# A change to a kernel

A Trainium2 kernel in raw Bass. Each change is traced through the code before it is run; then its result is given, and at the end why.

## The inputs

From the reference program:

~~~python
D_MODEL = 1024
BATCH = 1
SEQ = 256
DEPTH = 2
HEAD_DIM = 64
BLOCK = 128
A_HEADS = 8
A_KV_HEADS = 2
WINDOW = 128
B_HEADS = 8
FOX_BIAS_INIT = 3.0
C_HEADS = 8
IDX_HEADS = 4
IDX_DIM = 64
DSA_TOPK_MAX = 256
D_HEADS = 8
MLA_Q_RANK = 256
MLA_KV_RANK = 128
MLA_NOPE = 64
MLA_ROPE = 32
MLA_V = 64
ROPE_THETA = 10000.0
N_EXPERTS = 16
N_GROUPS = 4
EXPERTS_PER_GROUP = N_EXPERTS // N_GROUPS
TOPK_GROUPS = 1
TOPK_EXPERTS = 2
D_FF_EXPERT = 512
LN_EPS = 1e-5
RMS_EPS = 1e-6
ALPHA = (2 * DEPTH) ** 0.25
BETA = (8 * DEPTH) ** -0.25
N_EVEN = (DEPTH + 1) // 2
N_ODD = DEPTH // 2
MIX_WIDTH = A_HEADS * HEAD_DIM + B_HEADS * HEAD_DIM
EVEN_SIZES = (A_HEADS * HEAD_DIM, A_KV_HEADS * HEAD_DIM, A_KV_HEADS * HEAD_DIM,
              B_HEADS * HEAD_DIM, B_HEADS * HEAD_DIM, B_HEADS * HEAD_DIM, B_HEADS)
EVEN_VALUE_SLOTS = (2, 5)
ODD_VALUE_SLOTS = (2,)
N_SUB = 3
HALF_STEP = 0.5
D_FF = 2816
CONV_WIDTH = 4
EPS = 1e-6
LRU_WIDTH = D_MODEL
LRU_HEADS = 8
LRU_C = 8.0
def setup_inputs(seed=0):
    out = dict(first_inputs(seed))
    for name, value in second_inputs(seed + 1).items():
        if name != "x":
            out[name + "_2"] = value
    return out
def setup_inputs(seed=0):
    import zlib
    import numpy as np
    out = dict(_drawn_inputs(seed))
    spreads = {}
    factors = {'even_b_f': 40.008,
     'even_sinks': 2.713,
     'odd_q_norm': 8.0,
     'odd_kv_norm': 8.0,
     'lru_ba_2': 8.0,
     'lru_bx_2': 8.0,
     'ssd_conv_b_2': 3.327,
     'ssd_d_2': 3.231,
     'mlstm_conv_b_2': 2.97,
     'mlstm_norm_g_2': 2.886,
     'mlstm_skip_2': 4.309}
    for name, (base, spread) in spreads.items():
        noise = np.random.default_rng([zlib.crc32(name.encode()), seed]).standard_normal(out[name].shape)
        drawn = base * np.exp(spread * noise) if base else spread * noise
        out[name] = jnp.asarray(drawn.astype(out[name].dtype))
    for name, factor in factors.items():
        out[name] = (out[name] * factor).astype(out[name].dtype)
    return out
~~~

## The kernel

This version passes the check below. Parts that the changes do not touch are left out, as marked.

~~~python
from contextlib import ExitStack
import numpy as np
import concourse.bass as bass
from concourse import mybir
ALU = mybir.AluOpType
ACT = mybir.ActivationFunctionType
F32 = mybir.dt.float32
F32R = mybir.dt.float32r
AX = mybir.AxisListType
P = 128
T = 256
TT = T // P
D = 1024
KD = D // P
# ... lines 15 to 21 left out
NE, DFE = 16, 512
# ... lines 23 to 26 left out
AW = D
MOD_TURNS = {"moe0": 0, "moe1": 3, "ffn00": 6, "ffn01": 10, "ffn10": 14}
MOD_SUBS = {"moe1": (0,), "ffn00": (1, 2), "ffn01": (3,), "ffn10": (4,), "mlstm": (5,)}
LAST_TURN = {"moe0": 2, "moe1": 5, "ffn00": 9, "ffn01": 13, "ffn10": 17}
DENSE = 4
PACK = 8
# ... lines 33 to 38 stand in the diff
    return [m for m, x in enumerate(MOD_POINTS) if x == (i, at)]
N_UNIT = 2 * DENSE + NE - DENSE
def moe_pieces():
# ... lines 42 to 49 left out
PIECE_AT = {x: p for p, x in enumerate(MOE_PIECES)}
# ... lines 51 to 56 left out
PC = 256
# ... lines 58 to 65 left out
        self.name, self.kind, self.n, self.u, self.cb, self.ub, self.v2, self.me = name, kind, n, u, cb, ub, v2, me
# ... lines 67 to 69 left out
        self.pieces, self.used, self.n_proj, self.before = [], [], 0, None
# ... lines 71 to 137 left out
def make_plan(a):
    items, plan = [], []
    def project(r, w, spans=None, pc=PC):
        src = w.rearrange("(k p) n -> p k n", p=P)
        for lo, hi in spans or [(lo, min(lo + PW, w.shape[1])) for lo in range(0, w.shape[1], PW)]:
# ... lines 143 to 145 left out
        r.n_proj = len(r.pieces)
    def by_tile(r):
# ... lines 148 to 150 left out
        for p in range(4, r.n_proj):
            q = p + 1 if r.quarter[p] is None else p
            r.after_tile.setdefault(r.frees[q], []).append(p)
        r.frees += [whole[-3], whole[-1]]
    def output(r, w):
        src = w.rearrange("(k p) n -> p k n", p=P)
        for k in range(0, w.shape[0] // P, 4):
            r.pieces += [(len(items), D, k2, D, 2) for k2 in (0, 2)]
            items.append([(a0 * D, (a1 - a0, D), src[:, k + a0:k + a1, :]) for a0, a1 in ((0, 2), (2, 3), (3, 4))])
    u = chunks = units = v2 = moes = steps = splits = norms = used = pieces = 0
    for name in STAGES:
        r = Stage(name=name, kind=name.rstrip("01"), n=len(items), u=u, cb=chunks, ub=units, v2=v2, me=moes)
        r.wb, r.pb, r.sb = used, pieces, splits
# ... lines 164 to 197 stand in the diff
                used += 1
                r.forget_used = used
            used += -(-r.pieces[p][3] // P) if name in ("hyb", "mlstm") and p < r.n_proj else 1
            r.used.append(used)
# ... lines 202 to 207 left out
        plan.append(r)
    work = [r for r in plan if r.kind != "mod"]
    for r, after in zip(work, work[1:]):
        after.before = r
    for r, after in zip(plan, plan[1:]):
        r.scaled_by_pool = r.kind in ("even", "moe", "odd") and after.kind in ("even", "moe", "odd")
    return items, plan, v2
def program(nc, a, out):
    items, plan, v2_end = make_plan(a)
    with ExitStack() as ctx:
        sems = {}
        def S(name):
            if name not in sems:
                sems[name] = ctx.enter_context(nc.semaphore(name))
            return sems[name]
        def sb(name, shape, dt=F32):
# ... lines 224 to 227 left out
        XT = sb("XT", [P, KD, T])
# ... lines 229 to 246 left out
        WGH, WGL = (sb(n, [P, 2, 2 * KD * P], F32R) for n in ("WGH", "WGL"))
        WTH, WTL = (sb(n, [P, KD * 16], F32R) for n in ("WTH", "WTL"))
        XTB = sb("XTB", [P, 2, KD, T], F32R)
        XTH, XTL = XTB[:, 0, :, :], XTB[:, 1, :, :]
        with nc.sbuf_tensor("AR", [P, NAR], F32) as AR:
            pass
        WDH, WDL = (sb(n, [P, 2, D], F32R) for n in ("WDH", "WDL"))
        W3H, W3L = (sb(n, [P, PIECE], F32R) for n in ("W3H", "W3L"))
        HTH, HTL = (sb(n, [P, 2, 512], F32R) for n in ("HTH", "HTL"))
# ... lines 256 to 260 left out
        PS = ctx.enter_context(nc.psum_tensor("PS", [P, 8, 512], F32))
# ... lines 262 to 346 left out
        ZH = carve(4096, 8, T)
# ... lines 348 to 365 left out
        ZM = carve(4144, 16, T)
# ... lines 367 to 375 left out
        SPX = [XN[0:4, 1, i * T:(i + 1) * T] for i in range(4)] + [EM[0:4, 0:T], PM[0:4, 0:T]]
# ... lines 377 to 416 left out
        TILE_OF = {r.name: [(p, j) for p in range(r.n_proj) for j in range(-(-r.pieces[p][3] // P))]
# ... lines 418 to 435 left out
        def piece(r, p):
            n, width, c, w, k = r.pieces[p]
            b = (p + len(r.pieces)) % 2
            if k == KD:
                raw = ring[:, n % SLOTS, 0:KD * width].rearrange("p (k w) -> p k w", k=KD)[:, :, c:c + w]
            else:
                raw = ring[:, n % SLOTS, 0:4 * D].rearrange("p (k w) -> p k w", k=4)[:, c:c + k, :]
            if not r.quarter or p >= r.n_proj:
                flats = [W[:, b, :] for W in (WGH, WGL)]
            elif r.quarter[p] is None:
                flats = [WTH, WTL]
            else:
                half, at = r.quarter[p] // 2, r.quarter[p] % 2 * KD * P
                flats = [W[:, half, at:at + KD * P] for W in (WGH, WGL)]
            hi, lo = (W[:, 0:k * w].rearrange("p (k w) -> p k w", k=k) for W in flats)
            return raw, hi, lo
# ... lines 452 to 456 left out
        def expert_piece(r, p):
            s = p % 6
            raw = ring[:, (r.n + s // 3) % SLOTS, (s % 3) * PIECE:(s % 3 + 1) * PIECE]
            hi, lo = ((WGH[:, 0, :], WGL[:, 0, :]), (WGH[:, 1, :], WGL[:, 1, :]),
# ... lines 461 to 481 left out
        def packed_pair(i):
            x0 = ((i - PACK) // 2 % 2) * P
            src = PS[:, 6:8, :].rearrange("p b (k e s) -> p e (b k) s", k=4, e=2)
# ... lines 485 to 488 left out
        def _(sp):
# ... lines 490 to 505 left out
            def experts(r):
# ... lines 507 to 510 left out
                for p, (i, what, h) in enumerate(MOE_PIECES):
# ... lines 512 to 520 left out
                    if what == "down":
                        src = w_down[e].rearrange("a (c p) n -> p (a c) n", p=P)[:, 2 * h:2 * h + 2, :]
                    else:
                        src = (w_up if what == "up" else w_gate)[e].rearrange("a (k p) n -> p (a k) n", p=P)
                        src = src[:, 4 * h:4 * h + 4, :]
# ... lines 526 to 558 left out
        def _(pool):
            def ld(dst, src, name):
                pool.dma_start(dst, src, allow_slow_non_contiguous=True).then_inc(S(name), 16)
# ... lines 562 to 568 left out
            for name, (at, n) in ROWS.items():
                shape = a[name].shape
                names = "abcde"[:len(shape)]
                src = a[name].rearrange(f"{' '.join(names)} -> ({' '.join(names)})").rearrange("(r c) -> r c", c=P)
# ... lines 573 to 617 left out
            for n, r in enumerate(plan):
# ... lines 619 to 624 left out
                if r.name == "odd":
                    if r.n:
                        pool.wait_ge(S("w_used"), r.wb)
                    ld(WUQ, a["odd_w_uq"][0].rearrange("(k p) n -> p k n", p=P), "late_load")
                    ld(WUKV, a["odd_w_ukv"][0], "late_load")
                if r.name == "hyb":
                    if r.n:
                        pool.wait_ge(S("w_used"), r.wb)
# ... lines 633 to 644 left out
                if r.scaled_by_pool:
                    pool.wait_ge(S("ln_load"), 32 * (r.ln + 1))
                    pool.wait_ge(S("xt_ps"), 4 * (plan[n + 1].u + 1))
# ... lines 648 to 654 stand in the diff
                    pool.wait_ge(S("scaled"), TT * (r.ln + 1))
                    for t in range(TT):
# ... lines 657 to 668 left out
                if r.name == "mlstm":
                    pool.wait_ge(S("w_used"), r.wb)
                    pool.wait_ge(S("xt_ps"), 4 * (r.u + 1))
                    pool.wait_ge(S("later_load"), 16 * N_LATER)
                    for h in range(4):
                        if h == 2:
                            pool.wait_ge(S("row_ps"), r.v2 + 1)
# ... lines 676 to 684 left out
            if FINAL:
                if plan[-1].ln:
                    pool.wait_ge(S("x_ready"), plan[-1].ln)
# ... lines 688 to 691 left out
        def _(pe):
# ... lines 693 to 700 left out
            def trn(u, src):
                if u == 0:
                    pe.wait_ge(S("con_load"), 16)
                for t in range(TT):
                    pe.wait_ge(S(f"xn{t}"), u + 1)
                    for j in range(4):
                        for i in range(2):
                            ins = nc.tensor.transpose(PS[:, 4 + j, i * T + t * P:i * T + (t + 1) * P],
                                                      src[:, t, (2 * j + i) * P:(2 * j + i + 1) * P], ID)
                        if t == TT - 1:
                            ins.then_inc(S("xt_ps"), 1)
            def keep_warm(bank, n):
                for _ in range(n):
# ... lines 714 to 720 stand in the diff
                _, hi, lo = piece(r, p)
                last = p == len(r.pieces) - 1
                by_k = [(k, t) for k in range(2) for t in range(TT)]
                for k, t in sorted(by_k, key=lambda x: x[1]) if last else by_k:
                    if last and k == 0 and t == 1:
                        ins.then_inc(S("y0"), 1)
                    for q, (x_, w_) in enumerate(((XTH, hi), (XTH, lo), (XTL, hi))):
                        for h in range(2):
                            ins = mm(PSY[:, t, 512 * h:512 * h + 512], x_[:, k0 + k, t * P:(t + 1) * P],
                                     w_[:, k, 512 * h:512 * h + 512], start=p == r.n_proj and k == 0 and q == 0,
                                     stop=last and k == 1 and q == 2, skip_group_check=True)
                ins.then_inc(S("w_used"), 1)
            def project(r, evac):
                for p in range(r.n_proj):
                    w, i, c0 = r.pieces[p][3], p // 3, PC * (p % 3)
# ... lines 736 to 740 left out
                        pe.wait_ge(S("forget"), 1)
                    if c0 == 0 and i >= 2:
# ... lines 743 to 757 stand in the diff
                if j == 0:
                    pe.wait_ge(S("piece_lo"), r.pb + p + 1)
                if f >= banks:
# ... lines 761 to 768 stand in the diff
                ins.then_inc(S("w_used"), 1)
            def attention(r, units):
                groups = GROUPS[r.name]
                first = {i: g for g, (_, i) in enumerate(groups)}
# ... lines 773 to 835 left out
            def forget_gates(r):
# ... lines 837 to 840 left out
                ins.then_inc(S("w_used"), 1)
            def even(r):
                trn(r.u, X)
                pe.wait_ge(S("xt"), 8 * (r.u + 1))
# ... lines 845 to 849 left out
                pe.wait_ge(S("xt"), 8 * (r.u + 2))
                out_rows(r)
            def odd(r):
                trn(r.u, X)
                pe.wait_ge(S("xt"), 8 * (r.u + 1))
# ... lines 855 to 898 left out
                pe.wait_ge(S("xt"), 8 * (r.u + 2))
                out_rows(r)
            def hidden_layer(r, beside):
                turn = MOD_TURNS.get(r.name)
                def gate_up(j):
                    pe.wait_ge(S("lo_gu"), r.cb + j + 1)
# ... lines 905 to 918 stand in the diff
                    pe.wait_ge(S("hidden"), r.cb + j + 1)
                def rows(j, t, terms):
                    last = not exists(r, j, 1)
                    b = j % 2
                    for q in terms:
                        h_, w_ = ((HTH, WDH), (HTH, WDL), (HTL, WDH))[q]
                        for h in range(2):
                            ins = mm(PSY[:, t, 512 * h:512 * h + 512], h_[:, b, t * P:(t + 1) * P],
                                     w_[:, b, 512 * h:512 * h + 512], start=j == 0 and q == 0,
                                     stop=last and q == 2, skip_group_check=True)
                    return ins
                def down(j):
                    ready(j)
                    rows(j, 0, (0, 1, 2))
                    rows(j, 1, (0, 1, 2)).then_inc(S("w_used"), 1)
                def last_downs(j):
# ... lines 935 to 939 left out
                    rows(j, 1, (1, 2)).then_inc(S("w_used"), 1)
                    rows(j + 1, 1, (0, 1, 2)).then_inc(S("w_used"), 1)
                gate_up(0)
                beside()
                for j in range(CH * r.items):
                    if exists(r, j, 1):
                        gate_up(j + 1)
                    if turn is not None and j % 5 == 4 and j < 15:
                        if j == 4:
                            pe.wait_ge(S("row"), r.v2 + 1)
# ... lines 950 to 971 left out
            def gate_row(r):
                pe.wait_ge(S("diag"), r.v2 + 1)
                for j in range(2):
                    ins = mm(PS[:, 6 + j, :], ONES[:, 0:P],
                             DG[:, 4 * j:4 * j + 4, :].rearrange("p k d -> p (k d)"), start=True, stop=True)
                ins.then_inc(S("row_ps"), 1)
            def moe(r):
                base, units, picks = N_PIECE * r.me, N_UNIT * r.me, (NE - DENSE) * r.me
# ... lines 980 to 1013 left out
                def up_all(i, halves=(0, 1)):
                    for h in halves:
# ... lines 1016 to 1022 stand in the diff
                                pe.wait_ge(S("mod_out"), turn + 1)
                            ins = expand(6 + t if i else 2 + t, i, t, h, w)
# ... lines 1025 to 1027 left out
                def gate_all(i, h):
                    w = weights(i, "gate", h)
                    if h == 0:
                        if i:
                            pe.wait_ge(S("m_htl"), units + unit(i - 1, 1) + 1)
# ... lines 1033 to 1045 left out
                def gate_picked(i):
                    for h in range(2):
                        w = weights(i, "gate", h)
                        if h == 0 and i <= PACK:
                            pe.wait_ge(S("m_htl"), units + unit(i - 1, 1 if i == DENSE else 0) + 1)
                        if h == 0 and i > PACK:
                            pe.wait_ge(S("m_h"), units + unit(i - 1) + 1)
                        ins = expand(4, i, 0, h, w) if i < PACK else expand_packed(4, i, h, w)
                        ins.then_inc(S("m_used"), 1)
                def turned(i, t=0):
                    u = unit(i, t)
                    pe.wait_ge(S("m_h"), units + u + 1)
# ... lines 1058 to 1060 left out
                def down_all(i, halves=(0, 1)):
                    if i == 0:
                        pe.wait_ge(S("m_route"), 5 * r.me + 2)
                    for h in halves:
                        w = weights(i, "down", h)
                        for t in range(TT):
                            u = unit(i, t)
                            pe.wait_ge(S("m_htl"), units + u + 1)
                            for c in range(2):
                                lhs = slice((2 * h + c) * P, (2 * h + c + 1) * P)
                                for q, (h_, m) in enumerate(((HTH, 0), (HTH, 1), (HTL, 0))):
                                    for n in range(2):
                                        ins = mm(PSY[:, t, 512 * n:512 * n + 512], h_[:, u % 2, lhs],
                                                 w[m][:, c, 512 * n:512 * n + 512],
                                                 start=i == 0 and h == 0 and c == 0 and q == 0, stop=False,
                                                 skip_group_check=True)
                        ins.then_inc(S("m_used"), 1)
                def down_picked(i, h):
                    u = unit(i)
                    if h == 0:
                        pe.wait_ge(S("m_htl"), units + u + 1)
# ... lines 1082 to 1094 left out
                def down_last():
                    u = unit(NE - 1)
                    pe.wait_ge(S("m_htl"), units + u + 1)
# ... lines 1098 to 1107 left out
                def scattered_last():
# ... lines 1109 to 1118 left out
                    ins.then_inc(S("w_used"), 1)
                def gathered(i):
                    pe.wait_ge(S("m_pick"), picks + pair(i)[-1] - DENSE + 1)
                    if i == DENSE:
                        pe.wait_ge(S("x_ready"), r.ln)
                        pe.wait_ge(S("m_h"), units + unit(i - 1, 1) + 1)
# ... lines 1125 to 1132 left out
                def marks(i):
                    if i < DENSE:
                        pe.wait_ge(S("m_htl"), units + unit(i, 1) + 1)
                    elif i < PACK:
                        pe.wait_ge(S("m_h"), units + unit(i) + 1)
# ... lines 1138 to 1150 left out
                def scattered(i):
                    pe.wait_ge(S("m_s"), marked(r, i))
                    pe.wait_ge(S("m_yl"), sums + i - DENSE + 1)
                    for t in range(TT):
                        for y_ in (YH, YL):
                            for n in range(2):
                                ins = mm(PSY[:, t, 512 * n:512 * n + 512], SEL[:, i % 2, t * P:(t + 1) * P],
                                         y_[:, 512 * n:512 * n + 512], start=False, stop=False,
                                         skip_group_check=True)
                    ins.then_inc(S("m_sc"), 1)
                def slot(i):
                    if i == 2:
                        pe.wait_ge(S("m_htl"), units + unit(i - 1) + 1)
# ... lines 1164 to 1179 left out
                for k in range(KD):
                    pe.wait_ge(S("xt"), 8 * r.u + k + 1)
# ... lines 1182 to 1228 left out
            def ffn(r):
                trn(r.u, XN)
                hidden_layer(r, lambda: gate_row(r))
            def mod(r):
# ... lines 1233 to 1242 stand in the diff
                        pe.wait_ge(S("row"), r.v2 + 1)
                    if LRU_AT <= f < LRU_AT + 8:
# ... lines 1245 to 1254 left out
                for m, src in enumerate((AC, DTR)):
                    for t in range(TT):
                        ins = nc.tensor.transpose(PS[:, 1, 32 * m + 16 * t:32 * m + 16 * t + 16],
                                                  src[0:16, t * P:(t + 1) * P], ID[0:16, 0:16])
# ... lines 1259 to 1294 left out
                def squares(g):
                    pe.wait_ge(S("sq"), g + 1)
                    for j in range(4):
# ... lines 1298 to 1304 stand in the diff
                        squares(0)
                        lru_out(2)
# ... lines 1307 to 1316 left out
            def mlstm(r):
                trn(r.u, XN)
                def gates_add(k, src):
# ... lines 1320 to 1329 stand in the diff
                    if 4 <= f < 20:
                        pe.wait_ge(S("tile_out"), EV_BASE["mlstm"] + f - 3)
# ... lines 1332 to 1376 left out
                def values(h):
                    pe.wait_ge(S("pm"), h + 1)
                    pe.wait_ge(S("v2"), 2 * (h + 1))
                    for t in range(TT):
                        for s in range(t + 1):
                            c0 = s * T if t == s else P
                            ins = mm(PS[:, 4, MW + t:MW + t + 1], PM[:, c0:c0 + P], ONES[:, 0:1],
                                     start=s == 0, stop=s == t)
                    for t in range(TT):
                        for s in range(t + 1):
                            c0 = s * T if t == s else P
                            ins = mm(PS[:, 6 + t, :], PM[:, c0:c0 + P], VM[:, s, :], start=s == 0, stop=s == t)
                    ins.then_inc(S("num_ps"), 1)
                def normed(h):
                    pe.wait_ge(S("hn"), h + 1)
                    pe.wait_ge(S("v2"), 2 * min(h + 2, 4))
# ... lines 1393 to 1401 left out
                    scores(h + 1)
                    normed(h)
# ... lines 1404 to 1410 stand in the diff
                out_rows(r, 1)
            if plan[0].kind != "even":
                columns()
            for r in plan:
# ... lines 1415 to 1438 left out
        def _(act):
# ... lines 1440 to 1468 left out
            def trn_out(r, u, mod=False, norm=False):
                for k in range(KD):
                    act.wait_ge(S("xt_ps"), 4 * u + k // 2 + 1)
                    src = PS[:, 4 + k // 2, (k % 2) * T:(k % 2 + 1) * T]
                    if mod:
                        i = r.layer * 3 + r.sub
                        f(XT[:, k, :], src, ACT.Identity, scale=MODA[:, i, k:k + 1],
                          bias=MOD[:, r.layer, r.sub * 24 + k:r.sub * 24 + k + 1]).then_inc(S("xt"), 1)
                    elif norm and r is not plan[0]:
                        n = {"moe0": 0, "odd": 1, "moe1": 2}[r.name] * KD + k
                        f(XT[:, k, :], src, ACT.Identity, scale=col("ln_g", n), bias=col("ln_b", n))\
                            .then_inc(S("xt"), 1)
                    else:
                        f(XT[:, k, :], src, ACT.Copy).then_inc(S("xt"), 1)
            def squares(r):
                root_of_squares()
            def high(r, p):
# ... lines 1486 to 1489 left out
                if r.quarter and p < r.n_proj + 2:
                    if r.frees[p] is not None:
                        act.wait_ge(S("w_used"), r.used[r.frees[p]])
                    elif r.quarter[p] is not None:
                        act.wait_ge(S("gate_up"), r.cb - 1 + r.quarter[p] // 2)
                elif p >= 2:
                    act.wait_ge(S("w_used"), r.used[p - 2])
# ... lines 1497 to 1500 left out
                raw, hi, _ = piece(r, p)
                f(hi, raw, ACT.Copy).then_inc(S("piece_hi"), 1)
# ... lines 1503 to 1511 left out
            def gate_row_out(r):
                act.wait_ge(S("row_ps"), r.v2 + 1)
# ... lines 1514 to 1632 left out
            def mod_load(r, m):
# ... lines 1634 to 1639 left out
                src = a["ada_w_2"][turn // 9, k * P:(k + 1) * P, AW * (turn % 9):AW * (turn % 9 + 1)]
                act.dma_start(ADW[:, q % 2, :], src).then_inc(S(f"mod_land{q % 2}"), 16)
            def expert_high(r, p):
# ... lines 1643 to 1650 left out
                elif r.before:
                    act.wait_ge(S("w_used"), r.before.used[p - 2])
                raw, hi, _ = expert_piece(r, p)
                f(hi, raw, ACT.Copy).then_inc(S("m_hi"), 1)
            def split_high(r, j, gate_up):
                s, b = (r.n + j // CH) % SLOTS, j % 2
                gu, dn = raw_slot(r, j)
                if gate_up:
# ... lines 1659 to 1665 left out
                    elif r.before:
                        act.wait_ge(S("w_used"), r.before.used[j - 2])
                    f(WGH[:, b, :].rearrange("p (k f) -> p k f", f=P), gu, ACT.Copy).then_inc(S("hi_gu"), 1)
                else:
                    act.wait_ge(S(f"w_land{s}"), LANDS[r.n + j // CH])
                    if j >= 2:
                        act.wait_ge(S("w_used"), r.wb + j - 1)
                    f(WDH[:, b, :], dn, ACT.Copy).then_inc(S("hi_dn"), 1)
            def hidden_start(r):
                split_high(r, 1, True)
                if r.wb:
                    act.wait_ge(S("w_used"), r.wb)
# ... lines 1678 to 1703 left out
            def moe(r):
                base, units, picks = N_PIECE * r.me, N_UNIT * r.me, (NE - DENSE) * r.me
# ... lines 1706 to 1712 left out
                def silu(i, t=0):
                    u = unit(i, t)
                    act.wait_ge(S("m_used"), base + PIECE_AT[i, "gate", 1] + 1)
                    if u >= 2:
                        act.wait_ge(S("m_h"), units + u - 1)
                    f(SGM[:, u % 2, :], PS[:, 4 + t, :], ACT.Silu).then_inc(S("m_unit"), 1)
                def hidden_high(i, t=0):
                    u = unit(i, t)
                    act.wait_ge(S("m_tr"), units + u + 1)
                    f(HTH[:, u % 2, :], PS[:, 4 + t, :], ACT.Copy).then_inc(S("m_unit"), 1)
                def picked_high(i):
                    x0 = (i % 2) * P
                    act.wait_ge(S("m_xg"), picks + pair(i)[-1] - DENSE + 1)
                    if i >= PACK:
                        src, hi, _ = packed_pair(i)
                        f(hi, src, ACT.Copy).then_inc(S("m_xgh"), 2)
# ... lines 1729 to 1751 left out
                def packed_silu(i):
                    act.wait_ge(S("m_tr"), units + unit(i) + 1)
                    f(SGT, PS[:, 4, T:2 * T], ACT.Silu).then_inc(S("m_unit"), 1)
                def packed_high(i):
                    act.wait_ge(S("m_h"), units + unit(i) + 1)
# ... lines 1757 to 1763 left out
                act.wait_ge(S("w_used"), r.wb)
# ... lines 1765 to 1767 left out
                mod_load(r, 1)
                expert_high(r, 2)
# ... lines 1770 to 1776 stand in the diff
                    f(CACT, col("c_2", 0, KD), ACT.Silu).then_inc(S("c_act"), 1)
                after(0, "up", 0)
# ... lines 1779 to 1846 left out
            def tap(r, f_, raw, banks, dst, w, b, n, i):
                act.wait_ge(S("w_used"), r.wb + f_ + 1)
# ... lines 1849 to 1851 left out
            def tile_out(r, f_, dst, banks):
                act.wait_ge(S("w_used"), r.wb + f_ + 1)
                f(dst, PS[:, f_ % banks, 0:T], ACT.Copy).then_inc(S("tile_out"), 1)
            def hyb(r):
# ... lines 1856 to 1860 left out
                for f_, k in enumerate(HYB_TILES):
# ... lines 1862 to 1878 left out
                    elif k == 36:
                        act.wait_ge(S("w_used"), r.wb + f_ + 1)
# ... lines 1881 to 1942 left out
            def mlstm(r):
# ... lines 1944 to 1964 left out
                for h in range(4):
# ... lines 1966 to 1974 left out
                    for t in range(TT):
                        act.wait_ge(S("v2_ps"), 2 * h + t + 1)
                        f(VM[:, t, :], PS[:, 2 + t, :], ACT.Copy).then_inc(S("v2"), 1)
# ... lines 1978 to 1981 left out
                    for t, (c0, c1) in enumerate(((0, T), (T, MW))):
                        f(EM[:, c0:c1], PS[:, 4, c0:c1], ACT.Exp, bias=GTOK[:, 0, t, h:h + 1]).then_inc(S("em_exp"), 1)
                    if h == 0:
                        f(ZM, ZM, ACT.Silu).then_inc(S("zm"), 1)
# ... lines 1986 to 1997 left out
        def _(dve):
# ... lines 1999 to 2008 left out
            def tt(out_, x_, y_, op=ALU.mult):
                return V.tensor_tensor(out_, x_, y_, op)
# ... lines 2011 to 2015 left out
            def softplus(out_, x_, a_, e, d, w, beside=None):
# ... lines 2017 to 2033 left out
                c(ts(w, x_, 0.0, None, ALU.max))
                c(stt(out_, d, 2.0, w, ALU.mult, ALU.add))
            def low(r, p):
                if p >= len(r.pieces):
                    return
                dve.wait_ge(S("piece_hi"), r.pb + p + 1)
                raw, hi, lo = piece(r, p)
                tt(lo, raw, hi.bitcast(F32), ALU.subtract).then_inc(S("piece_lo"), 1)
# ... lines 2042 to 2048 left out
            def expert_low(r, p):
                if p >= N_PIECE:
                    return
# ... lines 2052 to 2061 stand in the diff
                def finish(t):
                    inverse(RSTD[:, t:t + 1], SD[:, t:t + 1], r.name, f"ln{t}")
                    if not r.scaled_by_pool:
# ... lines 2065 to 2068 left out
                    else:
                        ts(X[:, t, :], X[:, t, :], MV[:, t, 0:1], RSTD[:, t:t + 1], ALU.subtract, ALU.mult)\
                            .then_inc(S("xn1"), 1)
                for t in range(TT):
                    if t == 0:
                        dve.wait_ge(S("y0"), work.index(r) + 1)
                    else:
                        dve.wait_ge(S("w_used"), r.we)
# ... lines 2077 to 2107 left out
            def residual_gate(r):
                dve.wait_ge(S("row"), r.v2 + 1)
                for t in range(TT):
                    if t == 0:
                        dve.wait_ge(S("y0"), work.index(r) + 1)
                    else:
                        dve.wait_ge(S("w_used"), r.we)
# ... lines 2115 to 2118 left out
                dve.wait_ge(S("xres"), TT * (r.v2 + 2))
# ... lines 2120 to 2321 left out
            def split_low(r, j, gate_up):
                b = j % 2
                gu, dn = raw_slot(r, j)
                if gate_up:
                    dve.wait_ge(S("hi_gu"), r.cb + j + 1)
                    high = WGH[:, b, :].bitcast(F32).rearrange("p (k f) -> p k f", f=P)
                    tt(WGL[:, b, :].rearrange("p (k f) -> p k f", f=P), gu, high, ALU.subtract).then_inc(S("lo_gu"), 1)
                else:
                    dve.wait_ge(S("hi_dn"), r.cb + j + 1)
                    tt(WDL[:, b, :], dn, WDH[:, b, :].bitcast(F32), ALU.subtract).then_inc(S("lo_dn"), 1)
# ... lines 2332 to 2346 left out
            def hidden_layer(r):
                turn = MOD_TURNS.get(r.name)
                def hidden(j):
# ... lines 2350 to 2356 left out
                    if j >= 2:
                        dve.wait_ge(S("w_used"), r.wb + j - 1)
                    then(tt(HR[:, b, :], SG[:, b, :], PS[:, 4 + b, T:2 * T]))
                    then(V.tensor_copy(HTH[:, b, 0:T], HR[:, b, :]))
                    tt(HTL[:, b, 0:T], HR[:, b, :], HTH[:, b, 0:T].bitcast(F32), ALU.subtract).then_inc(S("hidden"), 1)
# ... lines 2362 to 2381 left out
                    if q is not None:
                        mod_product(q + 1)
# ... lines 2384 to 2392 stand in the diff
                turn = MOD_TURNS[r.name]
                def after(i, what, h):
                    expert_low(r, PIECE_AT[i, what, h] + 4)
                def hidden(i, t=0):
# ... lines 2397 to 2406 left out
                    if u >= 2:
                        dve.wait_ge(S("m_tr"), units + u - 1)
# ... lines 2409 to 2415 left out
                def picked_low(i):
                    x0 = (i % 2) * P
                    dve.wait_ge(S("m_xgh"), picks + pair(i)[-1] - DENSE + 1)
                    if i >= PACK:
                        src, hi, lo = packed_pair(i)
                        tt(lo, src, hi.bitcast(F32), ALU.subtract).then_inc(S("m_xgl"), 2)
                        return
                    tt(XTL[:, :, x0:x0 + P], PS[:, 6:8, :].rearrange("p b (k s) -> p (b k) s", s=P),
                       XTH[:, :, x0:x0 + P].bitcast(F32), ALU.subtract).then_inc(S("m_xgl"), 1)
# ... lines 2425 to 2558 left out
            def conv4(dst, x_, w, b, n, i, sem):
                for k in (2, 1):
                    c(stt(dst, x_[:, k:k + T], col(w, k * n + i), dst, ALU.mult, ALU.add))
                stt(dst, x_[:, 0:T], col(w, i), dst, ALU.mult, ALU.add).then_inc(S(sem), 1)
            def hyb(r):
# ... lines 2564 to 2570 left out
                for f_, k in enumerate(HYB_TILES):
# ... lines 2572 to 2589 left out
                    if f_ == DT_AT:
# ... lines 2591 to 2594 left out
                        dve.wait_ge(S("row_ps"), r.v2 + 1)
# ... lines 2596 to 2614 left out
                def gelu(q):
                    k = 2 * q
                    dve.wait_ge(S("gelu_tanh"), q + 1)
# ... lines 2618 to 2624 stand in the diff
                dve.wait_ge(S("acd"), 1)
                for t in range(TT):
                    for j in range(2):
# ... lines 2628 to 2669 left out
                def normed(g):
                    inverse(H2_RS[:, g, :], H2_RS[:, g, :], "hyb", g)
                    for k in range(4 * g, 4 * g + 4):
# ... lines 2673 to 2679 stand in the diff
                normed(1)
                low(r, r.n_proj + 6)
                low(r, r.n_proj + 7)
                residual_gate(r)
            def mlstm(r):
# ... lines 2685 to 2705 left out
                x_ = SPX[4]
# ... lines 2707 to 2712 left out
                c(stt(G_, PS[0:4, 6, 0:T], BF[0:4, 3:4], F_, ALU.add, ALU.subtract))
                c(V.tensor_tensor_scan(x_, ONES[0:4, :], G_, 0.0, ALU.mult, ALU.max))
                c(tt(MR_, F_, x_, ALU.add))
                c(ts(NMR, x_, -1.0))
# ... lines 2717 to 2724 left out
                    dve.wait_ge(S("kq_ps"), h + 1)
                    stt(PM, PS[:, 5, 0:MW], 512 ** -0.5, EM, ALU.mult, ALU.mult).then_inc(S("pm"), 1)
# ... lines 2727 to 2733 stand in the diff
                    dve.wait_ge(S("enm"), 1)
                    den = PS[:, 4, MW:MW + 2]
# ... lines 2736 to 2748 left out
                    for t in range(TT):
                        c(ts(HN[:, t, :], HN[:, t, :], MV[:, t, 0:1], RSTD[:, t:t + 1], ALU.subtract, ALU.mult))
# ... lines 2751 to 2757 left out
                    for j in range(4):
# ... lines 2759 to 2761 left out
                              col("mlstm_norm_g_2", k),
                              XC[:, k, :], ALU.mult, ALU.add))
                        c(tt(ZM[:, k, :], ZM[:, k, :], XC[:, k, :]))
# ... lines 2765 to 2771 stand in the diff
                low(r, r.n_proj + 7)
                modulation(r)
# ... lines 2774 to 2784 left out
            if plan[0].kind != "even":
                columns()
            for r in plan:
# ... lines 2788 to 2806 left out
~~~

## The check

Each version is built for the chip and then run in the instruction-level simulator with its race detector on. The run must end, and the outputs must be finite and agree with the reference within bounds. A version can fail by a data race, a semaphore race, a deadlock, NaN or inf, wrong values, a read of memory that it has not written, or a refusal by the build. The simulator fills memory that was never written with NaN and refuses most reads of bytes that still belong to an earlier tile. The race detector takes semaphore waits and drains, with what follows from them, as order. Queue order serves between TensorE's matmuls and transposes, except in the row-tile case below; on another engine it does not order a compute instruction's write after an earlier compute instruction's read, whatever the distance. It also counts as data races, when nothing orders them, two engines on one PSUM bank and 32-partition quadrant, reads included; two matmuls from different row tiles of one tiling mode into one bank and quadrant; and two Pool instructions in which different Q7 cores both read or both write the same 16 partitions, the cores being counted from each operand's start partition. A wait on an engine's compute instruction covers its earlier compute instructions. Most reads of SBUF or PSUM bytes last written under another tensor's name are refused, padding included.

## Change 1, to the kernel above

~~~diff
--- before.py
+++ after.py
@@ -33,6 +33,9 @@
 PIECE = 2048
 N_PIECE = 6 * NE
 MOD_SLOTS = (2, 5)
+X_PARTS = [(0, 1), (1, 1), (2, 2), (4, 2), (6, 2)]
+X_OF = [0, 1, 2, 2, 3, 3, 4, 4]
+XS = len(X_PARTS)
 MOD_POINTS = [(1, at) for at in range(6)] + [(2, 2), (2, 3)] + [(3, at) for at in range(6)] + [(4, 4)] * 2 + \
     [(5, 4)] * 2 + [(i, at) for i in (6, 7) for at in (1, 4, 4)]
 def mod_at(i, at):
@@ -164,34 +167,34 @@
         if name == "even":
             project(r, a["even_w_in"][0], EVEN_SPANS)
             output(r, a["w_o"][0])
-            u, units, splits = u + 2, units + 16, splits + KD
+            u, units, splits = u + 2, units + 16, splits + XS + KD // 2
         elif name == "odd":
             project(r, a["odd_w_in"][0])
             output(r, a["w_o"][1])
-            u, units, splits = u + 2, units + 16, splits + KD
+            u, units, splits = u + 2, units + 16, splits + XS + KD // 2
         elif r.kind == "moe":
             r.layer = int(name[-1])
             items.extend([None] * MOE_G)
-            splits += KD // 2
+            splits += XS
             u, moes = u + 1, moes + 1
         elif r.kind == "ffn":
             r.layer, r.i, r.sub = int(name[3]), int(name[4]), 2 * int(name[4])
             r.items, r.hs = FFN_G, steps
             items.extend([None] * FFN_G)
-            splits += KD // 2
+            splits += XS
             u, chunks, v2, steps = u + 1, chunks + CH * FFN_G, v2 + 1, steps + 2 * CH * FFN_G
         elif name == "hyb":
             r.layer, r.sub = 0, 1
             project(r, a["hyb_w_in_2"][0], HYB_SPANS, P)
             by_tile(r)
             output(r, a["hyb_w_out_2"][0])
-            u, v2, splits = u + 1, v2 + 1, splits + 3 * KD // 2
+            u, v2, splits = u + 1, v2 + 1, splits + XS + KD
         elif name == "mlstm":
             r.layer, r.sub = 1, 1
             project(r, a["mlstm_w_up_2"][0], None, P)
             by_tile(r)
             output(r, a["mlstm_w_down_2"][0])
-            u, v2, splits = u + 1, v2 + 1, splits + 3 * KD // 2
+            u, v2, splits = u + 1, v2 + 1, splits + XS + KD
         r.end = len(items)
         for p in range(len(r.pieces)):
             if name == "even" and p == 6:
@@ -648,7 +651,7 @@
                     if plan[n + 1].kind == "moe":
                         pool.wait_ge(S("m_route"), 5 * plan[n + 1].me + 5)
                     else:
-                        pool.wait_ge(S("x_low"), plan[n + 1].sb + KD // 2)
+                        pool.wait_ge(S("x_low"), plan[n + 1].sb + XS)
                     for t in range(TT):
                         nc.gpsimd.tensor_tensor(X[:, t, :], X[:, t, :], ROWB[:, 0, :], ALU.mult)\
                             .then_inc(S("scaled"), 1)
@@ -714,7 +717,7 @@
                     nc.tensor.transpose(PS[:, bank, 0:P], ID, ID)
             def out_rows(r, half=0):
                 for q in range(4):
-                    out_piece(r, r.n_proj + 4 * half + q, 2 * q, r.sb + KD // 2 * (1 + half))
+                    out_piece(r, r.n_proj + 4 * half + q, 2 * q, r.sb + XS + KD // 2 * half)
             def out_piece(r, p, k0, split):
                 pe.wait_ge(S("piece_lo"), r.pb + p + 1)
                 pe.wait_ge(S("x_low"), split + k0 // 2 + 1)
@@ -743,15 +746,29 @@
                         pe.wait_ge(S(evac), i - 1)
                     pe.wait_ge(S("piece_lo"), r.pb + p + 1)
                     _, hi, lo = piece(r, p)
-                    for t in range(TT):
-                        for k in range(KD):
-                            if p == 0 and t == 0 and k % 2 == 0:
-                                pe.wait_ge(S("x_low"), r.sb + k // 2 + 1)
-                            for q, (x_, w_) in enumerate(((XTH, hi), (XTH, lo), (XTL, hi))):
-                                ins = mm(PS[:, 4 * (i % 2) + 2 * t + c0 // 512, c0 % 512:c0 % 512 + w],
-                                         x_[:, k, t * P:(t + 1) * P], w_[:, k, :],
-                                         start=k == 0 and q == 0, stop=k == KD - 1 and q == 2)
+                    by_tile = [(k, t) for t in range(TT) for k in range(KD)]
+                    for k, t in sorted(by_tile) if p == 0 else by_tile:
+                        if p == 0 and t == 0:
+                            pe.wait_ge(S("x_low"), r.sb + X_OF[k] + 1)
+                        for q, (x_, w_) in enumerate(((XTH, hi), (XTH, lo), (XTL, hi))):
+                            ins = mm(PS[:, 4 * (i % 2) + 2 * t + c0 // 512, c0 % 512:c0 % 512 + w],
+                                     x_[:, k, t * P:(t + 1) * P], w_[:, k, :],
+                                     start=k == 0 and q == 0, stop=k == KD - 1 and q == 2)
                     ins.then_inc(S("w_used"), 1)
+            def first_tiles(r):
+                tiles = []
+                for f in range(2):
+                    p, j = TILE_OF[r.name][f]
+                    pe.wait_ge(S("piece_lo"), r.pb + p + 1)
+                    tiles.append(tuple(w[:, :, j * P:j * P + P] for w in piece(r, p)[1:]))
+                for k in range(KD):
+                    pe.wait_ge(S("x_low"), r.sb + X_OF[k] + 1)
+                    for f, (hi, lo) in enumerate(tiles):
+                        for q, (w_, x_) in enumerate(((hi, XTH), (hi, XTL), (lo, XTH))):
+                            ins = mm(PS[:, f, 0:T], w_[:, k, :], x_[:, k, :],
+                                     start=k == 0 and q == 0, stop=k == KD - 1 and q == 2)
+                        if k == KD - 1:
+                            ins.then_inc(S("w_used"), 1)
             def project_tile(r, f, banks):
                 p, j = TILE_OF[r.name][f]
                 w = min(P, r.pieces[p][3] - j * P)
@@ -761,8 +778,6 @@
                     pe.wait_ge(S("tile_out"), EV_BASE[r.name] + f - banks + 1)
                 _, hi, lo = piece(r, p)
                 for k in range(KD):
-                    if f == 0 and k % 2 == 0:
-                        pe.wait_ge(S("x_low"), r.sb + k // 2 + 1)
                     for q, (w_, x_) in enumerate(((hi, XTH), (hi, XTL), (lo, XTH))):
                         ins = mm(PS[0:w, f % banks, 0:T], w_[:, k, j * P:j * P + w], x_[:, k, :],
                                  start=k == 0 and q == 0, stop=k == KD - 1 and q == 2)
@@ -905,14 +920,17 @@
                     if j >= 2:
                         pe.wait_ge(S("hidden"), r.cb + j - 1)
                     b = j % 2
-                    for m in range(2):
-                        for k in range(KD):
-                            if j == 0 and m == 0 and k % 2 == 0:
-                                pe.wait_ge(S("x_low"), r.sb + k // 2 + 1)
-                            w = slice((m * KD + k) * P, (m * KD + k + 1) * P)
-                            for q, (w_, x_) in enumerate(((WGH, XTH), (WGH, XTL), (WGL, XTH))):
-                                ins = mm(PS[:, 4 + b, m * T:(m + 1) * T], w_[:, b, w], x_[:, k, :],
-                                         start=k == 0 and q == 0, stop=k == KD - 1 and q == 2)
+                    by_half = [(k, m) for m in range(2) for k in range(KD)]
+                    for k, m in sorted(by_half) if j == 0 else by_half:
+                        if j == 0 and m == 0:
+                            pe.wait_ge(S("x_low"), r.sb + X_OF[k] + 1)
+                            if k == 0:
+                                pe.wait_ge(S("xt"), 8 * r.u + 2)
+                        w = slice((m * KD + k) * P, (m * KD + k + 1) * P)
+                        for q, (w_, x_) in enumerate(((WGH, XTH), (WGH, XTL), (WGL, XTH))):
+                            ins = mm(PS[:, 4 + b, m * T:(m + 1) * T], w_[:, b, w], x_[:, k, :],
+                                     start=k == 0 and q == 0 and (m == 0 or j > 0), stop=k == KD - 1 and q == 2,
+                                     skip_group_check=j == 0)
                     ins.then_inc(S("gate_up"), 1)
                 def ready(j):
                     pe.wait_ge(S("lo_dn"), r.cb + j + 1)
@@ -1016,7 +1034,7 @@
                         w = weights(i, "up", h)
                         for t in range(TT):
                             if i == 0 and t == 0:
-                                pe.wait_ge(S("x_low"), r.sb + 2 * h + 2)
+                                pe.wait_ge(S("x_low"), r.sb + X_OF[4 * h + 3] + 1)
                             if i > 1 and h == 0:
                                 pe.wait_ge(S("m_h"), units + unit(i - 1, t) + 1)
                             if i == 3 and h == 0 and t == 1:
@@ -1233,10 +1251,10 @@
                 pass
             def hyb(r):
                 trn(r.u, XN)
-                for f in range(37):
+                first_tiles(r)
+                gate_row(r)
+                for f in range(2, 37):
                     project_tile(r, f, 6)
-                    if f == 1:
-                        gate_row(r)
                     if f == LRU_AT:
                         pe.wait_ge(S("late_load"), 64)
                         pe.wait_ge(S("conv"), 8)
@@ -1298,7 +1316,7 @@
                         ins = mm(PS[:, 4, 0:T], ONES[:, 0:P], XBC[:, 4 * g + j, :], start=j == 0, stop=j == 3)
                     ins.then_inc(S("sq_ps"), 1)
                 def lru_out(q):
-                    out_piece(r, r.n_proj + q, 2 * q, r.sb + KD // 2)
+                    out_piece(r, r.n_proj + q, 2 * q, r.sb + XS)
                 for h in range(18):
                     if h == 12:
                         pe.wait_ge(S("eh"), 2 * 11)
@@ -1320,10 +1338,10 @@
                     at = 64 * (k // 8) + 4 * (k % 8)
                     mm(PS[0:36, 6, 0:T], WGT[:, :, :, :, :].rearrange("p g m k e -> p (g m k e)")[:, at:at + 36], src,
                        start=k == 16, stop=k == 15).then_inc(S("gadd"), 1)
-                for f in range(32):
+                first_tiles(r)
+                gate_row(r)
+                for f in range(2, 32):
                     project_tile(r, f, 6)
-                    if f == 1:
-                        gate_row(r)
                     if f == 4:
                         pe.wait_ge(S("row"), r.v2 + 1)
                         pe.wait_ge(S("fold"), N_FOLD)
@@ -1404,7 +1422,7 @@
                 values(3)
                 pe.wait_ge(S("ym_read"), 3)
                 for q in range(4):
-                    out_piece(r, r.n_proj + q, 2 * q, r.sb + KD // 2)
+                    out_piece(r, r.n_proj + q, 2 * q, r.sb + XS)
                     if q == 1:
                         pe.wait_ge(S("den_read"), 4)
                         normed(3)
@@ -1770,7 +1788,7 @@
                 expert_high(r, 3)
                 act.wait_ge(S("con_load"), 32 + 32 * (r.me + 1))
                 f(TRI[:, :], TRI_IN, ACT.Copy).then_inc(S("m_prep"), 1)
-                act.wait_ge(S("x_low"), r.sb + KD // 2)
+                act.wait_ge(S("x_low"), r.sb + XS)
                 f(ST[0:1, 93:94], EPSC[0:1, 1:2], ACT.Silu)
                 if r.me == 0:
                     act.wait_ge(S("cols"), ROW_TILES)
@@ -2052,10 +2070,10 @@
                 dve.wait_ge(S("m_hi"), N_PIECE * r.me + p + 1)
                 raw, hi, lo = expert_piece(r, p)
                 tt(lo, raw, hi.bitcast(F32), ALU.subtract).then_inc(S("m_lo"), 1)
-            def split_tiles(n, k0, src):
-                V.tensor_copy(XTH[:, k0:k0 + 2, :], src).then_inc(S("x_high"), 1)
+            def split_tiles(n, k0, src, m=2):
+                V.tensor_copy(XTH[:, k0:k0 + m, :], src).then_inc(S("x_high"), 1)
                 dve.wait_ge(S("x_high"), n + 1)
-                tt(XTL[:, k0:k0 + 2, :], src, XTH[:, k0:k0 + 2, :].bitcast(F32), ALU.subtract).then_inc(S("x_low"), 1)
+                tt(XTL[:, k0:k0 + m, :], src, XTH[:, k0:k0 + m, :].bitcast(F32), ALU.subtract).then_inc(S("x_low"), 1)
             def residual_norm(r):
                 if r.ln:
                     dve.wait_ge(S("x_ready"), r.ln)
@@ -2384,9 +2402,10 @@
             def hidden_start(r):
                 split_low(r, 0, False)
             def split_x(r, again=False):
-                for k in range(0, KD, 2):
-                    dve.wait_ge(S("xt"), 8 * (r.u + again) + k + 2)
-                    split_tiles(r.sb + KD // 2 * again + k // 2, k, XT[:, k:k + 2, :])
+                parts = [(k, 2) for k in range(0, KD, 2)] if again else X_PARTS
+                for n, (k, m) in enumerate(parts):
+                    dve.wait_ge(S("xt"), 8 * (r.u + again) + k + m)
+                    split_tiles(r.sb + XS * again + n, k, XT[:, k:k + m, :], m)
             def moe(r):
                 base, units, picks = N_PIECE * r.me, N_UNIT * r.me, (NE - DENSE) * r.me
                 sums = (NE - DENSE + 1) * r.me
@@ -2618,7 +2637,7 @@
                     g, h_ = GA[:, k:k + 2, :], H2[:, k:k + 2, :]
                     c(stt(h_, h_, 1.0, g, ALU.add, ALU.mult))
                     c(stt(g, h_, 0.5, XL[:, k:k + 2, :], ALU.mult, ALU.mult))
-                    split_tiles(r.sb + KD // 2 + q, k, g)
+                    split_tiles(r.sb + XS + q, k, g)
                 dve.wait_ge(S("acd_ps"), 1)
                 c(ts(ACD[:, 0:32], PS[:, 1, 0:32], -1.0))
                 V.tensor_copy(ACD[:, 32:64], PS[:, 1, 32:64]).then_inc(S("acd"), 1)
@@ -2673,7 +2692,7 @@
                         c(stt(ZH[:, k, :], ZH[:, k, :], col("ssd_norm_g_2", k), H2_RS[:, g, :], ALU.mult, ALU.mult))
                         if k % 2 == 1:
                             dve.wait_ge(S("w_used"), r.used[r.n_proj + k // 2])
-                            split_tiles(r.sb + KD + k // 2, k - 1, ZH[:, k - 1:k + 1, :])
+                            split_tiles(r.sb + XS + KD // 2 + k // 2, k - 1, ZH[:, k - 1:k + 1, :])
                 normed(0)
                 mean_square(1)
                 low(r, r.n_proj + 5)
@@ -2727,7 +2746,7 @@
                 def out_split(q):
                     low(r, r.n_proj + q + 2)
                     dve.wait_ge(S("w_used"), r.used[r.n_proj + q])
-                    split_tiles(r.sb + KD + q, 2 * q, ZM[:, KD + 2 * q:KD + 2 * q + 2, :])
+                    split_tiles(r.sb + XS + KD // 2 + q, 2 * q, ZM[:, KD + 2 * q:KD + 2 * q + 2, :])
                 probs(0)
                 for h in range(4):
                     dve.wait_ge(S("num_ps"), h + 1)
@@ -2765,7 +2784,7 @@
                     mark().then_inc(S("ym_read"), 1)
                     if h == 2:
                         for k in range(0, KD, 2):
-                            split_tiles(r.sb + KD // 2 + k // 2, k, ZM[:, k:k + 2, :])
+                            split_tiles(r.sb + XS + k // 2, k, ZM[:, k:k + 2, :])
                 for q in range(1, 4):
                     out_split(q)
                 low(r, r.n_proj + 6)
~~~

### Trace

1. Hunks in order.
- Constants: `X_PARTS`, `X_OF`, `XS = 5`.
- `make_plan`: `splits` per stage, which feeds `r.sb`.
- Pool: `x_low` wait `+ XS`.
- `out_rows`: split base.
- `project`: piece 0 goes k-major over banks 0 and 2, with `x_low` waits.
- New `first_tiles`: tiles 0 and 1 in banks 0 and 1, with `piece_lo`, `x_low`, `w_used`.
- `project_tile`: loses its `x_low` wait.
- `gate_up`: j = 0 goes k-major in bank 4, with a new `xt` wait and new start flags.
- `up_all`: `x_low` value.
- `hyb` and `mlstm` on PE: `first_tiles`, `gate_row`, then the loop from 2; `lru_out` and mlstm bases.
- ACT moe: `x_low` value.
- DVE: `split_tiles` takes `m`, `split_x` walks five parts, and the later split indices move.

2. Parts. (0,1), (1,1), (2,2), (4,2), (6,2) cover k = 0, 1, 2–3, 4–5, 6–7. `X_OF` = 0,1,2,2,3,3,4,4 names exactly those parts. `split_x` waits `xt` at 8u + 1, 2, 4, 6, 8, the count after which the last k of the part has been copied by `trn_out`. With m = 1 the operands are `XT[:, 0:1, :]` and `XTH[:, 0:1, :]`, equal shapes in SBUF, legal on VectorE.

3. Do the totals agree with the increments? Each `split_tiles` gives one `x_high` and one `x_low`.
- even/odd: 5, then `again` with 4 at `sb + 5 + n`: 9 = `XS + KD // 2`.
- moe/ffn: 5 = `XS`.
- hyb: 5, then `sb + XS + q` for q = 0..3, then `sb + XS + KD // 2 + k // 2` with k = 1, 3, 5, 7: 13 = `XS + KD`.
- mlstm: 5, then `sb + XS + k // 2` four times, then `sb + XS + 4 + q` for q = 0..3 (the q = 0 call is left out): 13.

The in-function wait `x_high >= n + 1` therefore meets its own increment, as n counts the splits before it.

4. Consumers. `out_rows(r, 0)` uses `sb + 5` and adds k0 // 2 + 1 = 1..4, so 6..9: the four output splits of even/odd. `out_rows(r, 1)` uses `sb + 9`, so 10..13: the ZH or ZM second half. `lru_out(q)` and the mlstm calls use `sb + 5`, values 6..9. Pool and ACT wait `sb + 5`, the whole first split. `up_all` waits X_OF[3] + 1 = 3 for h = 0 (k 0–3 done) and X_OF[7] + 1 = 5 for h = 1. Other `x_low` waits in omitted lines cannot be judged; every printed one is adjusted.

5. Can the earlier split write XTH while an old matmul still reads it? The first write now follows `xt` 8u + 1 instead of 8u + 2. That `xt` follows `act.wait_ge(S("xt_ps"), 4 * u + ...)`, incremented by a transpose that PE runs after all matmuls of the stage before. The check states that a wait on a compute instruction covers its engine's earlier compute instructions. Closed. Between parts, part 1 writes only row k = 1 of XTH/XTL while PE reads k = 0: disjoint.

6. `project`, p = 0: i = 0, c0 = 0, so t = 0 uses bank 0 and t = 1 uses bank 2. Order is (0,0), (0,1), (1,0), … (7,1). Each bank has its own start at k = 0, q = 0, so neither start clears the other's bits. The wait comes at t = 0 and the same-k t = 1 follows it in order. The last `ins` is (7,1), after everything, so `w_used` still says the piece is read. For p > 0 the list is the old t-major order.

7. Bank 2 is now written after the first split rather than after all four. Could someone still read it? The Y sums there are evacuated before `xn0`/`xn1`, because those normalized rows derive from them, and `trn` waits on both before any transpose. Transposes and their ACT reads are in banks 4–7. No collision shows.

8. `gate_up`, j = 0, b = 0: both halves are in bank 4, which `trn` also fills with k = 0 (columns 0:T) and k = 1 (columns T:2T). The first split now needs only k = 0, so is ACT possibly still reading columns T:2T of bank 4 as PE starts? The old wait covered both copies. The new line `pe.wait_ge(S("xt"), 8 * r.u + 2)` at k = 0, m = 0 stands before the first matmul and requires both copies complete. Closed.

9. Flags for the interleave in one bank. (0,0,q=0) has start True: the Trainium skill's PSUM page says this clears the bits over the whole 2 KiB bank and overwrites the addressed columns. (0,0) q = 1, 2 add. (0,1,q=0) has `start` = False since m = 1 and j = 0; its columns' bits are clear, so it overwrites the transpose leftovers and sets them; later ones add. A second start would have wiped half 0's bits, but there is none. The stop at m = 0, k = 7 has no hardware effect, and m = 1 then finishes; `skip_group_check` is True for j = 0. For j > 0, `(m == 0 or j > 0)` is True and the halves run one after the other, as before. Final `ins` is (7,1), so `gate_up` covers both halves. `lo_gu` j + 1 covers all of WGH/WGL buffer b.

10. `first_tiles`: with pieces cut at P, f = 0 and 1 map to pieces 0 and 1, j = 0. Banks 0 and 1 are separate, each with one start. `x_low` goes up to `sb + 5`. At k = 7, f = 0's q = 2 matmul increments `w_used`, then f = 1's does: values wb + 1 and wb + 2, the order that `tap` and `tile_out` expect. ACT reading bank 0 after wb + 1 meets PE in other banks only. A narrow first piece would break the fixed width, but the spans for hyb are left out; mlstm has no spans, so it starts at full width.

11. New dependency: tile 0 now needs `piece_lo` pb + 2. Is there a cycle through `w_used` of tile 0? `high(r, p)` waits on `w_used` only if `r.frees[p]` is not None. `by_tile` schedules `range(4, r.n_proj)` after tiles, so pieces 0–3 are the initial fill, in the four quarters, and the printed branch makes them wait on the former stage's `gate_up`, `r.cb - 1 + quarter // 2`, already issued. Exact positions of `high(r, 1)` and `low(r, 1)` in ACT and DVE order are left out. Nothing printed puts them behind tile 0.

12. `project_tile` without `x_low`: its first call is f = 2, after `first_tiles` waited for all five parts on the same queue. Banks 2..5 come next; banks 4 and 5 were copied by ACT before those parts. `gate_row` writes banks 6 and 7 at the same place in order, also after all copies. Its `diag` wait is unchanged. Printed loop hooks start at f = 4 or later positions, and f = 6 still waits `tile_out` base + 1.

13. The riskiest access is the j = 0 matmul into bank 4 while the k = 1 copy may be pending; the new `xt` wait closes it, and the lone start keeps the two halves' sums. The index arithmetic balances for all stages. What remains is the unseen issue position of piece 1's split. The forecast is a pass.

Verdict before the run: it passes the check (chance of passing: 88 in 100).

### Result

The version passed the check. It also gave the right result on a Trainium2 chip.

## Why change 1 passed

A near version failed with a data race:

~~~text
PsumBankConflict: PSUM bank conflict (core 0): PE WRITE(PS) and the earlier Activation READ(PS) both use PSUM bank 4, partitions 0-31, and nothing orders them: the earlier instruction is Activation instruction #672 and engine PE is only synchronized with Activation instructions through #671.
Prior Instruction I-17497 : ACT Activation wait:S[xt_ps]>=25 out=[dt.float32@XT_set+256:[[2048, 128], [1, 256]]] in=[dt.float32@PS_set+2304:[[4096, 128], [1, 256]], dt.float32@MOD_set+1:[[144, 128], [1, 1]], dt.float32@MODA_set+1:[[48, 128], [1, 1]], 0] func=ActivationFunctionType.Identity  update:S[xt]++1
[cut]
~~~

From that version to this one:

~~~diff
--- before.py
+++ after.py
@@ -925,4 +925,6 @@
                         if j == 0 and m == 0:
                             pe.wait_ge(S("x_low"), r.sb + X_OF[k] + 1)
+                            if k == 0:
+                                pe.wait_ge(S("xt"), 8 * r.u + 2)
                         w = slice((m * KD + k) * P, (m * KD + k + 1) * P)
                         for q, (w_, x_) in enumerate(((WGH, XTH), (WGH, XTL), (WGL, XTH))):
~~~

The narrow place is the first matmul of `gate_up(0)`. `trn` puts transposed tiles k = 0 and k = 1 into the two halves of PSUM bank 4, and `gate_up(0)` writes that same bank (`PS[:, 4 + b, ...]`, b = 0). The first part is now k = 0 alone, so `split_x` waits only for `xt` at 8u + 1. Its `x_low` therefore vouches for the k = 0 copy and says nothing of the k = 1 copy. Before the change the first split waited for 8u + 2, which covered both.

`pe.wait_ge(S("xt"), 8 * r.u + 2)`, placed before the first matmul, restores that order.

The near version lacks only these lines. Its message shows Activation reading PS at 2304 = 4·512 + 256, which is bank 4, column T. It writes XT at 256, which is k = 1, under `xt_ps` >= 25 = 4·6 + 1. PE was synchronized only through #671, likely the k = 0 copy; the copy at fault is #672. The PE matmul is not named; it is likely the one at j = 0, m = 0, k = 0.

The columns differ, yet the check counts two engines on one bank and quadrant, and the Trainium skill's PSUM page calls that a hardware error. The single start at k = 0, m = 0 also keeps the second half from clearing the first half's bits.

The trace in hindsight. The forecast was right. Step 8 decided it: it found the pending k = 1 copy and the `xt` wait that closes it; step 9 rightly traced the flags.

Step 11 is false in "waits on `w_used` only if `r.frees[p]` is not None": the printed `elif p >= 2` branch also waits on `w_used`, at `r.used[p - 2]`, for example for p >= `r.n_proj + 2` in the quartered stages.

Step 7 is false in "`trn` waits on both before any transpose": the printed loop waits on `xn0`, issues the transposes of t = 0, and only then waits on `xn1`. Both waits still stand before the matmuls of `project` in PE's order, so the conclusion about bank 2 is not affected.

Steps 4, 7, 10, 11 and 12 leaned partly on left-out lines: other `x_low` waits, the emptying of the Y banks, the hyb spans, the place of piece 1's split and the value of `LRU_AT`. The pass shows that none of these breaks this version in the simulator.

To carry over. When a first wait is cut to a finer part, check whether the old, coarser wait also covered another engine's read of the same PSUM bank, even in other columns, and give the writer that wait explicitly.
